# A change to a kernel

A Trainium2 kernel in raw Bass. Each change is traced through the code before it is run; then its result is given, and at the end why.

## The inputs

From the reference program:

~~~python
D_MODEL = 1024
BATCH = 1
SEQ = 512
DEPTH = 1
LRU_WIDTH = 1024
LRU_BLOCKS = 16
LRU_BLOCK_W = LRU_WIDTH // LRU_BLOCKS
CONV_WIDTH = 4
LRU_C = 8.0
HEAD_DIM = 64
N_Q_HEADS = 16
N_KV_HEADS = 4
Q_PER_KV = N_Q_HEADS // N_KV_HEADS
ATTN_WIDTH = N_Q_HEADS * HEAD_DIM
KV_WIDTH = N_KV_HEADS * HEAD_DIM
WINDOW = 128
BLOCK = 128
ROPE_THETA = 10000.0
D_FF = 2816
MACARON_SCALE = 0.5
NORM_EPS = 1e-6
MASK_VALUE = -1e30
IN_WIDTH = 2 * LRU_WIDTH + ATTN_WIDTH + 2 * KV_WIDTH + 2 * D_MODEL
IN_SPLITS = (
    LRU_WIDTH,
    2 * LRU_WIDTH,
    2 * LRU_WIDTH + ATTN_WIDTH,
    2 * LRU_WIDTH + ATTN_WIDTH + KV_WIDTH,
    2 * LRU_WIDTH + ATTN_WIDTH + 2 * KV_WIDTH,
    2 * LRU_WIDTH + ATTN_WIDTH + 2 * KV_WIDTH + D_MODEL,
)
DEPTH_2 = 2
GRID_W = 64
CTX_LEN = 256
N_EVEN = (DEPTH_2 + 1) // 2
N_ODD = DEPTH_2 // 2
EPS = 1e-6
FOURIER_GROUPS = 4
FOURIER_GROUP_DIM = 128
FOURIER_WIDTH = FOURIER_GROUPS * FOURIER_GROUP_DIM
CONV_GROUPS = 4
CONV_WIDTH_2 = 512
CONV_K = 3
def setup_inputs(seed=0):
    out = dict(first_inputs(seed))
    for name, value in second_inputs(seed + 1).items():
        if name != "x":
            out[name + "_2"] = value
    return out
def setup_inputs(seed=0):
    import zlib
    import numpy as np
    out = dict(_drawn_inputs(seed))
    spreads = {}
    factors = {'lru_b_a': 8.0,
     'lru_b_x': 8.0,
     'attn_sinks': 4.373,
     'ffn2_post_g': 2.977,
     'ctx_2': 4.66,
     'b_mod_2': 4.467,
     'norm_mix_g_2': 6.726,
     'norm_ffn_g_2': 35.295,
     'q_norm_g_2': 64.0,
     'k_norm_g_2': 64.0,
     'sink_logit_2': 8.0,
     'b_router_g_2': 64.0,
     'b_router_e_2': 64.0}
    for name, (base, spread) in spreads.items():
        noise = np.random.default_rng([zlib.crc32(name.encode()), seed]).standard_normal(out[name].shape)
        drawn = base * np.exp(spread * noise) if base else spread * noise
        out[name] = __import__('jax').numpy.asarray(drawn.astype(out[name].dtype))
    for name, factor in factors.items():
        out[name] = (out[name] * factor).astype(out[name].dtype)
    return out
~~~

## The kernel

This version passes the check below. Parts that the changes do not touch are left out, as marked.

~~~python
from contextlib import ExitStack
import numpy as np
import concourse.bass as bass
from concourse import mybir
F32 = mybir.dt.float32
F32R = mybir.dt.float32r
I32 = mybir.dt.int32
U32 = mybir.dt.uint32
ACT = mybir.ActivationFunctionType
ALU = mybir.AluOpType
AX = mybir.AxisListType
P = 128
D = 1024
KT = D // P
S = 512
C = 256
SC = S + C
FF = 2816
FT = FF // P
HD = 64
# ... lines 21 to 31 left out
SLOT = FT * P
CHUNK = 2 * KT * P
PIECE = KT * P
DOWN_PIECES = -(-SLOT // PIECE)
GU_ROUNDS = FF // P // 2
# ... lines 37 to 43 stand in the diff
TT = SC // P
LT = S // P
ZERO = 256
# ... lines 47 to 51 left out
HEADS = [8 * (j // 4) + j % 4 + 4 * s for j in range(PAIRS) for s in range(2)]
MOD_GROUPS = 2 * 6 * D // MODC // 2
# ... lines 54 to 56 left out
def dense_plan():
    rounds, loads, plan, at = 1, 0, {}, {"w": 0, "d": 0}
    for name, chunks, n in DENSE:
        kind = "d" if name.startswith("down") else "w"
        plan[name] = (rounds, loads, at[kind])
# ... lines 62 to 73 left out
    at, out = 0, {}
# ... lines 75 to 81 left out
def program(nc, d):
    ctx = ExitStack()
    with ctx:
        def sb(name, shape, dt=F32):
            return ctx.enter_context(nc.sbuf_tensor(name, shape, dt))
        def sem(name):
            return ctx.enter_context(nc.semaphore(name))
        plan = dense_plan()
# ... lines 90 to 98 left out
        w_low = [sb(f"w_low{s}", [P, SLOT], F32R) for s in range(2)]
# ... lines 100 to 102 left out
        w_high = sb("w_high", [P, 2, PIECE], F32R)
# ... lines 104 to 110 left out
        mod = sb("mod", [P, 2, 6, KT, 2])
# ... lines 112 to 124 left out
        def part(at, shape):
            n = int(np.prod(shape))
            assert at + n <= BIG, (at, shape)
            v = big[:, at:at + n]
            names = "abcd"[:len(shape)]
            return v.rearrange(f"p ({' '.join(names)}) -> p {' '.join(names)}",
                               **{c: x for c, x in zip(names, shape)}) if len(shape) > 1 else v
        ident, ones = const("ident"), const("ones")
        u1 = ar_u[:, 0:KT * S].rearrange("p (k t) -> p k t", k=KT)
        u2 = ar_u[:, :].rearrange("p (k t) -> p k t", k=KT)
# ... lines 135 to 146 left out
        flat = [v[:, :, :].rearrange("p k t -> p (k t)") for v in (act_high, act_low)]
# ... lines 148 to 160 left out
        qt2 = part(0, [KT, S])
        kt2 = part(KT * S, [2, SC])
        v2 = part(KT * S + 2 * SC, [TT, C])
        att2 = KT * S + 2 * SC + TT * C
# ... lines 165 to 171 left out
        u2_low = u_split[:, :].rearrange("p (k t) -> p k t", k=KT)
# ... lines 173 to 176 left out
        ring_at = 24 * SC - FT * S, FT * S - PIECE
        assert TT * 2 * P >= PIECE and 24 * SC + TT * 2 * P + DFT_AT["c_lat"][0] <= FT * S + ring_at[1]
        even_ring = [flat[1][:, a:a + PIECE] for a in ring_at]
        ffn_ring = [w_high[:, h, :] for h in range(2)]
        dft = part(24 * SC + TT * 2 * P, [DFT_AT["c_lat"][0]])
        csd = dft[:, 0:2 * P]
        c_ctx = dft[:, 2 * P:2 * P + 2 * C].rearrange("p (l t) -> p l t", l=2)
# ... lines 184 to 189 stand in the diff
        xT = part(m0 + D, [KT, MB])
        hsil = part(m0 + 2 * D, [EF])
        hmul = part(m0 + 2 * D + EF, [EF])
        hT = part(m0 + 3 * D, [EF // P, MB])
        ysb = part(m0 + 3 * D + EF, [EF])
        yrows = [[part((2 * t + x) * D, [D]) for x in range(2)] for t in range(TT)]
# ... lines 196 to 201 stand in the diff
        elog = part(rt + 456, [TT, NE])
        oh = [part(rt + 648 + 192 * n, [TT, NE]) for n in range(2)]
        both = part(rt + 1032, [TT, NE])
        rank = part(rt + 1224, [TT, NE])
        over = part(rt + 1416, [TT, NE])
        wr = part(rt + 1608, [KT, ROUTE])
# ... lines 208 to 220 left out
        bank = [ctx.enter_context(nc.psum_tensor(f"bank{i}", [P, 512], F32)) for i in range(8)]
        loaded = sem("loaded")
        lru_loaded, dft_loaded, wr_loaded = sem("lru_loaded"), sem("dft_loaded"), sem("wr_loaded")
        wload = [sem(f"wload{s}") for s in range(2)]
        full = [sem(f"full{j}") for j in range(4)]
        free = [sem(f"free{j}") for j in range(4)]
        phase_done = sem("phase_done")
        mod_load, mod_full, mod_free, mrow_ready, mod_turned = (sem(n) for n in ("mod_load", "mod_full", "mod_free", "mrow_ready", "mod_turned"))
        zeros_ready = sem("zeros_ready")
        sq_ready, ssum_ready, std_ready, u_ready = (sem(n) for n in ("sq_ready", "ssum_ready", "std_ready", "u_ready"))
        cond_ready, cxt_loaded = sem("cond_ready"), sem("cxt_loaded")
        wh_ready, wh_used, wl_ready = sem("wh_ready"), sem("wh_used"), sem("wl_ready")
        mh_ready, mu_ready, mx_ready = (sem(n) for n in ("mh_ready", "mu_ready", "mx_ready"))
        un_ready, uh_ready, ah_ready, act_ready = (sem(n) for n in ("un_ready", "uh_ready", "ah_ready", "act_ready"))
        xbr_ready, xc_ready, raw_ready = sem("xbr_ready"), sem("xc_ready"), sem("raw_ready")
        lin_full, lin_free = sem("lin_full"), sem("lin_free")
        gates_ready, decay_ready, msq_ready, mult_ready = (sem(n) for n in ("gates_ready", "decay_ready", "msq_ready", "mult_ready"))
        gate_ready = sem("gate_ready")
        rope_full, rope_free, rope_ready = sem("rope_full"), sem("rope_free"), sem("rope_ready")
        qsq_ready, qsum_full, qstd_ready, qn_ready = (sem(n) for n in ("qsq_ready", "qsum_full", "qstd_ready", "qn_ready"))
        q_staged, s_full, s_evac, max_ready = (sem(n) for n in ("q_staged", "s_full", "s_evac", "max_ready"))
        exp_ready, t_full, t_evac = (sem(n) for n in ("exp_ready", "t_full", "t_evac"))
# ... lines 243 to 249 stand in the diff
                           "up_full", "sg_ready", "h_ready", "htp_full", "ht_ready", "y_ready", "y_written", "y_last", "got0", "got1",
                           "sum_ready", "sum_tr", "sum_read", "w2_done")} for l in range(2)]
        mload = [[sem(f"mload{c}_{l}") for c in range(6)] for l in range(2)]
        mdone = [[sem(f"mdone{c}_{l}") for c in range(2)] for l in range(2)]
        yb_zeroed, stored = sem("yb_zeroed"), sem("stored")
# ... lines 255 to 267 left out
        def att_groups(second, n):
            lo, hi, _ = att_tiles(second, n)
# ... lines 270 to 272 left out
        ROUNDS = PAIRS // 2
# ... lines 274 to 394 left out
        def _(pe):
# ... lines 396 to 405 left out
            def turn_modulation(g):
                pe.wait_ge(mrow_ready, 1 + g)
                for t in range(4):
                    mm = nc.tensor.matmul(bank[6][:, 2 * t:2 * t + 2], mrow[:, t * P:(t + 1) * P], const("quads"), start=True, stop=True)
                mm.then_inc(mod_turned, 1)
            def dense(name, its, rhs, norm=None, after=None):
                r0, l0, _ = plan[name]
                with pe.Fori(0, its) as i:
                    for j in range(4):
                        s = j // 2
                        if j % 2 == 0:
                            pe.wait_ge(wload[s], 16 * l0 + 16 + i * 16)
                        pe.wait_ge(free[j], r0 + i)
                        for k in range(KT):
                            w = slot[s][:, (j % 2) * KT * P + k * P:(j % 2) * KT * P + (k + 1) * P]
                            m = rhs(j, k)
                            if j == 0:
                                normed(norm, k)
                            mm = nc.tensor.matmul(bank[j][:, 0:m.shape[1]], w, m, start=(k == 0), stop=(k == KT - 1))
                        mm.then_inc(full[j], 1)
                        if after:
                            after(i, j)
            def split_products(out, piece, low, high, ready, first, last, free_piece=True):
                n = len(high)
                for k in range(n):
                    if ready:
                        ready(k)
                    for part_of, flag in ((high, first and k == 0), (low, False)):
                        mm = nc.tensor.matmul(out, piece[0][k], part_of[k], start=flag, stop=False)
                if free_piece:
                    mm.then_inc(wh_used, 1)
                for k in range(n):
                    mm = nc.tensor.matmul(out, piece[1][k], high[k], start=False, stop=(last and k == n - 1))
                return mm
            def tiles_of(view, n):
                return [view[:, k * P:(k + 1) * P] for k in range(n)]
            def gate_up(n, mod, norm):
                r0, _, _ = plan[f"gu{n}"]
                w0 = PIECES_BEFORE[n]
                uh, ul = ([u[:, k, :] for k in range(KT)] for u in (u_high, u_low))
                with pe.Fori(0, GU_ROUNDS) as i:
                    for j in range(4):
                        s, h = j // 2, j % 2
                        pe.wait_ge(wl_ready, w0 + j + 1 + i * 4)
                        pe.wait_ge(free[j], r0 + i)
                        piece = tiles_of(w_high[:, h, :], KT), tiles_of(w_low[s][:, h * PIECE:(h + 1) * PIECE], KT)
                        split_products(bank[j][:, :], piece, ul, uh, (lambda k: normed(norm, k)) if j == 0 else None, True, True).then_inc(full[j], 1)
# ... lines 453 to 466 stand in the diff
                w0 = PIECES_BEFORE[n] + 4 * GU_ROUNDS
                with pe.Fori(0, 2) as i:
                    for t in range(4):
                        s, j = t % 2, (0, 2, 1, 3)[t]
                        pe.wait_ge(free[j], r0 + i)
                        for p in range(DOWN_PIECES):
# ... lines 473 to 478 stand in the diff
                        mm.then_inc(full[j], 1)
            def paired(name, its, low, high, ready):
                r0, _, _ = plan[name]
                w0 = PIECES_BEFORE[name]
                with pe.Fori(0, its) as i:
                    for s in range(2):
                        for j in range(4):
                            h = j // 2
                            a, n = ((0, S), (S, C))[j % 2]
                            if j % 2 == 0:
                                pe.wait_ge(wl_ready, w0 + 2 * s + h + 1 + i * 4)
                            pe.wait_ge(free[j], r0 + s + i * 2)
                            piece = tiles_of(even_ring[h], KT), tiles_of(w_low[s][:, h * PIECE:(h + 1) * PIECE], KT)
                            split_products(bank[j][:, 0:n], piece, [low[:, k, a:a + n] for k in range(KT)],
                                           [high[:, k, a:a + n] for k in range(KT)], ready if s + j == 0 else None, True, True,
                                           free_piece=j % 2).then_inc(full[j], 1)
            def norm_sum(u, context=False):
                n = norms[0]
                norms[0] += 1
                for k in range(KT):
                    pe.wait_ge(sq_ready, KT * n + k + 1)
                    mm = nc.tensor.matmul(bank[4][:, :], ones, u[:, k, 0:S], start=(k == 0), stop=(k == KT - 1))
                    if context:
                        mm = nc.tensor.matmul(bank[5][:, 0:C], ones, u[:, k, S:SC], start=(k == 0), stop=(k == KT - 1))
                mm.then_inc(ssum_ready, 1)
            def normed(n, k):
                if n:
                    pe.wait_ge(u_ready, KT * (n - 1) + k + 1)
            def ffn(n, n_norm):
                mod = (n - 1) * MOD_GROUPS
                for half in range(2):
                    modulate(mod, half)
# ... lines 511 to 517 stand in the diff
            def attend(second, u0, qs, sm, pT, yo, kt, v):
                def scores(i, m):
                    n, kv = m % LT, m // LT
                    lo, hi, _ = att_tiles(second, n)
                    at = 0 if second else 2 * (m % 2)
# ... lines 523 to 534 left out
                def spread(i, m, late=False):
# ... lines 536 to 538 left out
                    for g in range(2, groups) if late else range(min(groups, 2)):
                        at = groups_before(second, 0, m) + g
# ... lines 541 to 547 left out
                def values(i, m):
                    n, kv = m % LT, m // LT
                    lo, hi, _ = att_tiles(second, n)
# ... lines 551 to 562 left out
                def turn(i, m):
                    pe.wait_ge(y_norm, u0 + m + 3 + 8 * i)
                    nc.tensor.transpose(bank[6 + m % 2][:, P:2 * P], yo[:, m % 2, :], ident).then_inc(turn_full, 1)
                att_schedule(pe, [(2, spread), (0, scores), (2, spread_late), (3, values), (4, turn)], 4)
            def moe_layer(l):
# ... lines 568 to 577 stand in the diff
                        pe.wait_ge(q["xt_cp"], t)
                    for k in range(KT):
                        tr = nc.tensor.transpose(bank[k // 4][:, (k % 4) * P:(k % 4 + 1) * P], u2[:, k, t * P:(t + 1) * P], ident)
# ... lines 581 to 583 left out
                pe.wait_ge(q["onehot"], l + 1)
                for j in range(nt):
                    mm = nc.tensor.matmul(bank[4][0:NE, 0:2], both[:, j, :], ones[:, 0:2], start=(j == 0), stop=(j == nt - 1))
                mm.then_inc(q["counts"], 1)
                pe.wait_ge(q["nblk"], l + 1)
# ... lines 589 to 595 left out
                        mm = nc.tensor.matmul(bank[3][:, t * NE:(t + 1) * NE], ones if j < t else const("before"), both[:, j, :],
                                         start=(j == 0), stop=(j == t))
# ... lines 598 to 728 left out
            for g in range(4):
# ... lines 730 to 742 left out
                for t in range(2):
                    nc.tensor.matmul(bank[4][:, 0:C], ac[:, LT + t, 0:P], c_ctx[:, t, :], start=(t == 0), stop=False)
                    mm = nc.tensor.matmul(bank[4][:, 0:C], ac[:, LT + t, P:2 * P], s_ctx[:, t, :], start=False, stop=(t == 1))
                mm.then_inc(dft_full, 1)
            phase.end()
            paired("even_out", 2, y_low, y_high, lambda k: pe.wait_ge(mx_ready if k % 2 else mu_ready, (2 if k % 2 else 3) * KT + k // 2 + 1))
            phase.end()
# ... lines 750 to 773 stand in the diff
                    pe.wait_ge(qsq_ready, x + 1)
                    if x > 0:
# ... lines 776 to 778 left out
                if x - ROPE_LAG in ROTATED:
                    pe.wait_ge(qn_ready, x - ROPE_LAG + 1)
                    pe.wait_ge(rope_free, 10 + ROTATED.index(x - ROPE_LAG) + 1)
                    nc.tensor.matmul(bank[6][:, :], const("swap2"), HEAD_TILES[x - ROPE_LAG], start=True, stop=True).then_inc(rope_full, 1)
# ... lines 783 to 790 left out
        def _(act):
            phase = Phase(act)
            norms = [0]
            def squares(src, u, a=0, last=True, after=None):
                for k in range(KT):
# ... lines 796 to 798 left out
                    if last:
                        i.then_inc(sq_ready, 1)
            def std(context=False):
# ... lines 802 to 804 left out
                if context:
                    i = nc.scalar.activation(rs[:, S:SC], bank[5][:, 0:C], ACT.Sqrt, bias=const("eps"), scale=1.0 / D)
                i.then_inc(std_ready, 1)
            def shifts(l, which, n_norm, context):
                for k in range(KT):
                    act.wait_ge(un_ready, KT * (n_norm - 6) + k + 1)
                    for st, a, n in ((0, 0, S), (1, S, C))[:1 + context]:
                        i = nc.scalar.activation(u2[:, k, a:a + n], u2[:, k, a:a + n], ACT.Identity, bias=mod[:, l, 3 * which, k, st:st + 1])
                    i.then_inc(u_ready, 1)
            def before_norm(name, its, order=(0, 1, 2, 3)):
                r0 = plan[name][0]
                with act.Fori(0, its) as i:
                    for n, j in enumerate(order):
                        act.wait_ge(full[j], r0 + 1 + i)
                        nc.scalar.activation(f[:, bass.ds(4 * i + n, 1), :].rearrange("p a t -> p (a t)"), bank[j][:, :], ACT.Copy)
                        nc.scalar.activation(u1[:, bass.ds(4 * i + n, 1), :].rearrange("p a t -> p (a t)"), bank[j][:, :],
                                             ACT.Square).then_inc(free[j], 1)
                act.drain().then_inc(sq_ready, KT)
            def evacuate(name, its, dst, n=S):
                r0 = plan[name][0]
                with act.Fori(0, its) as i:
                    for j in range(4):
                        act.wait_ge(full[j], r0 + 1 + i)
                        nc.scalar.activation(dst(4 * i + j), bank[j][:, 0:n], ACT.Copy).then_inc(free[j], 1)
            def high(s, at, ring, load, used, rings=ffn_ring):
                if load is not None:
                    act.wait_ge(wload[s], load)
# ... lines 832 to 839 stand in the diff
                r0, l0, _ = plan[name]
                w0 = PIECES_BEFORE[name]
# ... lines 842 to 853 left out
            def ffn(n):
                w0 = PIECES_BEFORE[n]
                r0, l0, _ = plan[f"gu{n}"]
                halves = [slice(h * PIECE, (h + 1) * PIECE) for h in range(2)]
# ... lines 858 to 891 left out
            def attend(second, u0, qs, sm, pT, yo):
                def exps(i, m):
# ... lines 894 to 896 left out
                    for s in range(2):
                        nc.scalar.activation(sm[:, m % 4, s, 0:per * P], sm[:, m % 4, s, 0:per * P], ACT.Exp,
                                             bias=st[:, 4 + s:5 + s], accum_out=st[:, 6 + s:7 + s])
                    nc.scalar.activation(st[:, 8:10], st[:, 10:12], ACT.Exp)
                    act.drain().then_inc(exp_ready, 1)
                def copies(i, m, late=False):
                    per, groups = att_groups(second, m % LT)
                    for g in range(2, groups) if late else range(min(groups, 2)):
                        at = groups_before(second, 0, m) + g
                        w = min(4, 2 * per - 4 * g) * P
                        act.wait_ge(t_full, groups_before(second, i, m) + g + 1)
                        nc.scalar.activation(pT[:, m % 2, 4 * g * P:4 * g * P + w], bank[4 + at % 2][:, 0:w],
                                             ACT.Copy).then_inc(t_evac, 1)
                def copies_late(i, m):
                    copies(i, m, late=True)
                def outputs(i, m):
                    n, kv = m % LT, m // LT
                    act.wait_ge(turn_full, u0 + m + 3 + 8 * i)
                    nc.scalar.activation(f[:, bass.ds(4 * kv + i, 1), n * P:(n + 1) * P].rearrange("p a t -> p (a t)"),
                                         bank[6 + m % 2][:, P:2 * P], ACT.Copy).then_inc(o_evac, 1)
                att_schedule(act, [(2, copies), (1, exps), (2, copies_late), (4, outputs)], 4)
            def moe_layer(l):
# ... lines 919 to 924 stand in the diff
                    row = row_bufs[t % len(row_bufs)]
                    act.wait_ge(q["xt_tr"], t + 1)
                    if t > 0 and t % len(row_bufs) == 0:
                        act.wait_ge(q["xt_out"], 16 * t)
                    nc.scalar.activation(row[:, 0:512], bank[0][:, :], ACT.Copy)
                    nc.scalar.activation(row[:, 512:D], bank[1][:, :], ACT.Copy).then_inc(q["xt_cp"], 1)
# ... lines 931 to 934 left out
                act.wait_ge(q["eexp_in"], l + 1)
# ... lines 936 to 1075 left out
            for g in range(4):
                if g > 0:
                    act.wait_ge(dft_full, g)
                for h in range(3):
                    act.wait_ge(ac_full, 3 * g + h + 1)
                    nc.scalar.activation(ac[:, 2 * h:2 * h + 2, :], bank[h][:, :], ACT.Copy).then_inc(ac_ready, 1)
                act.wait_ge(dft_full, g + 1)
                nc.scalar.activation(yt[:, g, 0:S], bank[3][:, :], ACT.Copy)
                nc.scalar.activation(yt[:, g, S:SC], bank[4][:, 0:C], ACT.Copy).then_inc(dft_evac, 1)
            phase.end()
            paired_first("even_out")
            for k in range(KT):
                nc.scalar.activation(y_high[:, k, :], yt[:, k, :], ACT.Copy).then_inc(mh_ready, 1)
            paired_highs("even_out", 2)
            phase.end()
            squares(cxt[:, :, :], u2, S, last=False)
# ... lines 1092 to 1104 stand in the diff
                if x == KT:
                    act.drain()
# ... lines 1107 to 1112 stand in the diff
                    if x < 4:
                        a, n = ((0, S), (S, C))[j % 2]
                        dst = kt2[:, j // 2, a:a + n]
                    else:
                        a, t = ((0, 2), (2, 2), (4, 1), (5, 1))[j]
                        dst, n = v2[:, a:a + t, :], t * C
                    nc.scalar.activation(dst, bank[j][:, 0:n], ACT.Copy).then_inc(free[j], 1)
# ... lines 1120 to 1135 left out
        def _(dve):
# ... lines 1137 to 1145 left out
            def pre_norm(g, u):
                rsqrt(S)
                for k in range(KT):
                    nc.vector.scalar_tensor_tensor(u[:, k, :], lat[:, k, :], g[:, k:k + 1], rs[:, 0:S], ALU.mult,
                                                   ALU.mult).then_inc(u_ready, 1)
            def post_norm(g):
                for k in range(KT):
                    nc.vector.scalar_tensor_tensor(f[:, k, :], f[:, k, :], g[:, k:k + 1], rs[:, 0:S], ALU.mult, ALU.mult)
                    dve.drain()
                    nc.vector.tensor_tensor(lat[:, k, :], lat[:, k, :], f[:, k, :], ALU.add).then_inc(u_ready, 1)
            def mod_norm(l, which, context, shift=False):
                rsqrt(SC if context else S)
                for k in range(KT):
                    parts = [(0, lat, 0, S)] + ([(1, cxt, S, C)] if context else [])
                    for st, src, a, n in parts:
                        i = nc.vector.scalar_tensor_tensor(u2[:, k, a:a + n], src[:, k, :], amod[:, l, which, st, k:k + 1],
                                                       rs[:, a:a + n], ALU.mult, ALU.mult)
                    if shift:
                        dve.drain()
                        for st, src, a, n in parts:
                            i = nc.vector.tensor_scalar(u2[:, k, a:a + n], u2[:, k, a:a + n], mod[:, l, 3 * which, k, st:st + 1], None,
                                                        ALU.add)
                    i.then_inc(u_ready if shift else un_ready, 1)
            def modulation_rows(g):
                dve.wait_ge(mod_full, 3 + g * 2)
                dve.wait_ge(mod_turned, 1 + g)
                nc.vector.tensor_copy(mrow, bank[5][:, :]).then_inc(mrow_ready, 1)
            def modulation(g):
                dve.wait_ge(mod_turned, 2 + g)
                nc.vector.tensor_tensor(modf[:, bass.ds(8 * g, 8)], bank[6][:, 0:8], bm[:, bass.ds(8 * g, 8)], ALU.add).then_inc(mod_free, 1)
            def ffn(n, pre, post):
                mod = (n - 1) * MOD_GROUPS
# ... lines 1178 to 1242 left out
            def moe_layer(l):
# ... lines 1244 to 1249 left out
                def first_max(dst, cand, src, best, desc, n):
# ... lines 1251 to 1255 left out
                    nc.vector.tensor_tensor(dst, cand, bc(scal[:, 11, 0:nt], n), ALU.is_equal)
                    dve.drain()
                sc = lambda x: scal[:, x, 0:nt]
# ... lines 1259 to 1266 stand in the diff
                dve.drain().then_inc(q["gexp_in"], 1)
                dve.wait_ge(q["gexp"], l + 1)
                over_last(sc(1), gev, ALU.add)
# ... lines 1270 to 1486 left out
            for l in range(2):
                for w, g in ((0, "norm_mix"), (1, "norm_ffn")):
                    for st in range(2):
                        nc.vector.scalar_tensor_tensor(amod[:, l, w, st, :], mod[:, l, 3 * w + 1, :, st], 1.0,
                                                       vec(g)[:, l * KT:(l + 1) * KT], ALU.add, ALU.mult)
            dve.drain()
            mod_norm(0, 0, True, shift=True)
            phase.end()
            w2 = vec("conv_w2")
            for t in range(4):
                bt, ct, ht, yc = pt[:, 4 + t, :], pt[:, 8 + t, :], pt[:, 12 + t, :], yt[:, 4 + t, :]
                nc.vector.tensor_tensor(ct, ct, ht, ALU.mult)
# ... lines 1499 to 1501 left out
                for a, n in ((0, S), (S, C)):
# ... lines 1503 to 1509 left out
            def gated_add(name, l, its, context):
                r0 = plan[name][0]
                g1 = mod[:, l, 2, :, :].rearrange("p k c -> p (k c)")
                with dve.Fori(0, its) as i:
                    for j in range(4):
                        dve.wait_ge(full[j], r0 + 1 + i)
                        if context:
                            k, st = 2 * i + j // 2, j % 2
                        else:
                            k, st = 4 * i + j, 0
# ... lines 1520 to 1523 left out
                        nc.vector.scalar_tensor_tensor(xv, bank[j][:, 0:n], small[:, 64 + j:65 + j], xv, ALU.mult,
                                                       ALU.add).then_inc(free[j], 1)
            for k in range(1, KT, 2):
                dve.wait_ge(mh_ready, 3 * KT + k + 1)
                nc.vector.tensor_tensor(y_low[:, k, :], yt[:, k, :], y_high[:, k, :].bitcast(F32), ALU.subtract).then_inc(mx_ready, 1)
            gated_add("even_out", 0, 4, True)
            phase.end()
            mod_norm(0, 1, True)
            moe_layer(0)
            mod_norm(1, 0, True)
            for x in range(len(HEAD_TILES) + ROPE_LAG):
                if x < len(HEAD_TILES):
                    a, n = HEAD_TILES[x], HEAD_TILES[x].shape[1]
                    dve.wait_ge(qstd_ready, x + 1)
                    nc.vector.reciprocal(tmp[:, 2 + x % 2, 0:n], tmp[:, 2 + x % 2, 0:n])
                    dve.drain()
# ... lines 1540 to 1552 left out
        def _(pool):
# ... lines 1554 to 1589 left out
            def low(s, at, ring, count, rings=ffn_ring):
                pool.wait_ge(wh_ready, count)
                nc.gpsimd.tensor_tensor(w_low[s][:, at], slot[s][:, at], rings[ring][:, 0:at.stop - at.start].bitcast(F32),
                                        ALU.subtract).then_inc(wl_ready, 1)
# ... lines 1594 to 1650 left out
            w0 = PIECES_BEFORE["merge"]
            halves = [slice(h * PIECE, (h + 1) * PIECE) for h in range(2)]
            for h in range(2):
                low(0, halves[h], h, w0 + h + 1)
            for k in range(KT):
                pool.wait_ge(mh_ready, KT + k + 1)
                nc.gpsimd.tensor_tensor(u1_low[:, k, :], u1[:, k, :], u1_high[:, k, :].bitcast(F32), ALU.subtract).then_inc(mu_ready, 1)
            with pool.Fori(0, KT - 1) as i:
                for j in range(4):
                    low(1 if j < 2 else 0, halves[j % 2], j % 2, w0 + j + 3 + i * 4)
            for h in range(2):
                low(1, halves[h], h, w0 + MERGE_PIECES - 1 + h)
            phase.end()
            ffn(2)
            paired_lows("even_in", 4, u2, u2_low, u2_high, 2 * KT)
# ... lines 1666 to 1671 stand in the diff
            phase.end()
            moe_layer(1)
# ... lines 1674 to 1732 left out
    order = np.concatenate([np.arange(h * HD, (h + 1) * HD) for h in HEADS])
    w_in, w_in2, qkv = x["w_in"][0], x["w_in_even_2"][0], x["w_qkv_2"][0]
# ... lines 1735 to 1777 left out
~~~

## The check

Each version is built for the chip and then run in the instruction-level simulator with its race detector on. The run must end, and the outputs must be finite and agree with the reference within bounds. A version can fail by a data race, a semaphore race, a deadlock, NaN or inf, wrong values, a read of memory that it has not written, or a refusal by the build. The simulator fills memory that was never written with NaN and refuses most reads of bytes that still belong to an earlier tile. The race detector takes semaphore waits and drains, with what follows from them, as order. Queue order serves between TensorE's matmuls and transposes, except in the row-tile case below; on another engine it does not order a compute instruction's write after an earlier compute instruction's read, whatever the distance. It also counts as data races, when nothing orders them, two engines on one PSUM bank and 32-partition quadrant, reads included; two matmuls from different row tiles of one tiling mode into one bank and quadrant; and two Pool instructions in which different Q7 cores both read or both write the same 16 partitions, the cores being counted from each operand's start partition. A wait on an engine's compute instruction covers its earlier compute instructions. Most reads of SBUF or PSUM bytes last written under another tensor's name are refused, padding included.

## Change 1, to the kernel above

~~~diff
--- before.py
+++ after.py
@@ -37,7 +37,7 @@
 FFN_PIECES = 4 * GU_ROUNDS + KT * DOWN_PIECES
 MERGE_PIECES = 4 * KT
 PIECES_BEFORE, _n = {}, 0
-for _name, _pieces in ((1, FFN_PIECES), ("mixer", 2 * KT), ("merge", MERGE_PIECES), (2, FFN_PIECES), ("even_in", 2 * KT), ("even_out", KT)):
+for _name, _pieces in ((1, FFN_PIECES), ("mixer", 2 * KT), ("merge", MERGE_PIECES), (2, FFN_PIECES), ("even_in", 2 * KT), ("even_out", KT), ("qkv", KT + 4)):
     PIECES_BEFORE[_name] = _n
     _n += _pieces
 ROUTE = NG + NE
@@ -184,6 +184,8 @@
         s_ctx = dft[:, 2 * P + 2 * C:2 * P + 4 * C].rearrange("p (l t) -> p l t", l=2)
         c_lat = ar_f[:, 0:4 * S].rearrange("p (l t) -> p l t", l=4)
         s_lat = tmp[:, :, :]
+        assert att2 <= FT * S and KT * SC <= ring_at[0]
+        h_high, h_low = flat[1][:, 0:KT * SC].rearrange("p (k t) -> p k t", k=KT), u2_low
         wslot = [part(2048 * c, [2048]) for c in range(6)]
         m0 = 6 * 2048
         xg = part(m0, [D])
@@ -196,6 +198,7 @@
         row_bufs = [xg] + [part(m0 + 4 * D + EF + n * D, [D]) for n in range(2)]
         rt = m0 + 7 * D + EF
         lg = part(rt, [TT, ROUTE])
+        lgT = part(m0 + D, [SC])
         ge = part(rt + 216, [TT, NG])
         gsel = part(rt + 240, [TT, NG])
         ecand = part(rt + 264, [TT, NE])
@@ -243,7 +246,7 @@
         o_full, y_norm, turn_full, o_evac = (sem(n) for n in ("o_full", "y_norm", "turn_full", "o_evac"))
         ac_full, ac_ready, dft_full, dft_evac, conv_ready = (sem(n) for n in ("ac_full", "ac_ready", "dft_full", "dft_evac", "conv_ready"))
         mrg_ready = sem("mrg_ready")
-        routing = {n: sem(n) for n in ("logits", "gexp_in", "gexp", "eexp_in", "eexp", "onehot", "counts", "nblk", "starts", "cmp",
+        routing = {n: sem(n) for n in ("lg_full", "lg_copied", "logits", "gexp_in", "gexp", "eexp_in", "eexp", "onehot", "counts", "nblk", "starts", "cmp",
                                        "exp_row", "expert", "ranks", "tab_in", "tab_full", "table")}
         moe = [routing | {n: sem(f"{n}_{l}") for n in
                           ("xt_tr", "xt_cp", "xt_out", "gathered", "xt_full", "xt_ready", "gate_full",
@@ -453,14 +456,14 @@
                         if j < 2:
                             modulate(mod + i, j)
                     turn_modulation(mod + i)
-            def split_dense(name, its, w0, parts, ready):
+            def split_dense(name, its, w0, parts, ready, rings=ffn_ring):
                 r0, _, _ = plan[name]
                 with pe.Fori(0, its) as i:
                     for j in range(4):
                         s, h = j // 2, j % 2
                         pe.wait_ge(wl_ready, w0 + j + 1 + i * 4)
                         pe.wait_ge(free[j], r0 + i)
-                        piece = tiles_of(w_high[:, h, :], KT), tiles_of(w_low[s][:, h * PIECE:(h + 1) * PIECE], KT)
+                        piece = tiles_of(rings[h], KT), tiles_of(w_low[s][:, h * PIECE:(h + 1) * PIECE], KT)
                         split_products(bank[j][:, :], piece, *parts[j], ready[j], True, True).then_inc(full[j], 1)
             def down(n):
                 r0, _, _ = plan[f"down{n}"]
@@ -473,6 +476,7 @@
                             at, ring = down_piece(t, p)
                             pe.wait_ge(wl_ready, w0 + DOWN_PIECES * t + p + 1 + i * (4 * DOWN_PIECES))
                             ks = range(at.start // P, at.stop // P)
+                            pe.wait_ge(act_ready, 1 + FT * (n - 1) + ks.stop)
                             piece = tiles_of(w_high[:, ring, :], len(ks)), tiles_of(w_low[s][:, at], len(ks))
                             mm = split_products(bank[j][:, :], piece, [act_low[:, k, :] for k in ks], [act_high[:, k, :] for k in ks],
                                                 None, p == 0, p == DOWN_PIECES - 1)
@@ -511,7 +515,6 @@
                 norm_sum(u1)
                 turn_modulation(mod)
                 gate_up(n, mod + 1, n_norm)
-                pe.wait_ge(act_ready, 1 + FT * n)
                 down(n)
                 norm_sum(u1)
                 phase.end()
@@ -568,10 +571,14 @@
                 q, nt = moe[l], TILES_OF[l]
                 pe.wait_ge(wr_loaded, 16 * (l + 1))
                 for k in range(KT):
-                    normed(8 + 2 * l, k)
-                    for t in range(nt):
-                        mm = nc.tensor.matmul(bank[2 + t][:, 0:ROUTE], u2[:, k, t * P:(t + 1) * P], wr[:, k, :],
-                                              start=(k == 0), stop=(k == KT - 1))
+                    normed(8 + l, k)
+                    mm = nc.tensor.matmul(bank[2][0:ROUTE, :], wr[:, k, :], u2[:, k, 0:S], start=(k == 0), stop=(k == KT - 1))
+                    if nt == TT:
+                        mm = nc.tensor.matmul(bank[3][0:ROUTE, 0:C], wr[:, k, :], u2[:, k, S:SC], start=(k == 0), stop=(k == KT - 1))
+                mm.then_inc(q["lg_full"], 1)
+                pe.wait_ge(q["lg_copied"], l + 1)
+                for t in range(nt):
+                    mm = nc.tensor.transpose(bank[4][:, t * ROUTE:(t + 1) * ROUTE], lgT[0:ROUTE, t * P:(t + 1) * P], ident[0:ROUTE, 0:ROUTE])
                 mm.then_inc(q["logits"], 1)
                 def rows(t):
                     if t > 0:
@@ -750,24 +757,31 @@
             norm_sum(u2, context=True)
             moe_layer(0)
             norm_sum(u2, context=True)
-            dense("q2", 2, lambda j, k: u2[:, k, 0:S], norm=9)
-            r0, l0, _ = plan["kv2"]
+            w0 = PIECES_BEFORE["qkv"]
+            split_dense("q2", 2, w0, [[[v[:, k, 0:S] for k in range(KT)] for v in (h_low, h_high)]] * 4,
+                        [lambda k: pe.wait_ge(mu_ready, 3 * KT + KT // 2 + k + 1), None, None, None], even_ring)
+            r0 = plan["kv2"][0]
             def keys(j):
+                h = j // 2
                 a, n = ((0, S), (S, C))[j % 2]
-                for k in range(KT):
-                    mm = nc.tensor.matmul(bank[j][:, 0:n], slot[0][:, (j // 2) * KT * P + k * P:(j // 2) * KT * P + (k + 1) * P],
-                                          u2[:, k, a:a + n], start=(k == 0), stop=(k == KT - 1))
-                mm.then_inc(full[j], 1)
+                if j % 2 == 0:
+                    pe.wait_ge(wl_ready, w0 + KT + h + 1)
+                piece = tiles_of(even_ring[h], KT), tiles_of(w_low[0][:, h * PIECE:(h + 1) * PIECE], KT)
+                split_products(bank[j][:, 0:n], piece, [h_low[:, k, a:a + n] for k in range(KT)],
+                               [h_high[:, k, a:a + n] for k in range(KT)], None, True, True, free_piece=j % 2).then_inc(full[j], 1)
             def values(j):
+                if j == 0:
+                    pe.wait_ge(wl_ready, w0 + KT + 4)
                 for at, t in enumerate(((0, 1), (2, 3), (4,), (5,))[j]):
+                    out, tok = bank[j][:, at * C:(at + 1) * C], slice(t * P, (t + 1) * P)
                     for k in range(KT):
-                        mm = nc.tensor.matmul(bank[j][:, at * C:(at + 1) * C], u2[:, k, t * P:(t + 1) * P], slot[1][:, k * C:(k + 1) * C],
-                                              start=(k == 0), stop=(k == KT - 1))
+                        wh = even_ring[k // 4][:, (k % 4) * C:(k % 4 + 1) * C]
+                        nc.tensor.matmul(out, h_high[:, k, tok], wh, start=(k == 0), stop=False)
+                        nc.tensor.matmul(out, h_high[:, k, tok], w_low[1][:, k * C:(k + 1) * C], start=False, stop=False)
+                        mm = nc.tensor.matmul(out, h_low[:, k, tok], wh, start=False, stop=(k == KT - 1))
                 mm.then_inc(full[j], 1)
             for x in range(len(HEAD_TILES) + ROPE_LAG):
                 if x < 8:
-                    if x % 4 == 0:
-                        pe.wait_ge(wload[x // 4], 16 * (l0 + 1))
                     pe.wait_ge(free[x % 4], r0 + x // 4)
                     (keys, values)[x // 4](x % 4)
                 if x < len(HEAD_TILES):
@@ -832,8 +846,8 @@
                 if used is not None:
                     act.wait_ge(wh_used, used)
                 nc.scalar.activation(rings[ring][:, 0:at.stop - at.start], slot[s][:, at], ACT.Copy).then_inc(wh_ready, 1)
-            def paired_first(name):
-                _, l0, _ = plan[name]
+            def paired_first(name, stream=None):
+                _, l0, _ = plan[stream or name]
                 for h in range(2):
                     high(0, slice(h * PIECE, (h + 1) * PIECE), h, 16 * (l0 + 1), PIECES_BEFORE[name] - 1 + h, even_ring)
             def paired_highs(name, its, evac=None):
@@ -919,6 +933,11 @@
                 q, nt = moe[l], TILES_OF[l]
                 act.dma_start(wr, d["wr"][l]).then_inc(wr_loaded, 16)
                 shifts(l, 1, 8 + 2 * l, nt == TT)
+                act.wait_ge(q["lg_full"], l + 1)
+                i = nc.scalar.activation(lgT[0:ROUTE, 0:S], bank[2][0:ROUTE, :], ACT.Copy)
+                if nt == TT:
+                    i = nc.scalar.activation(lgT[0:ROUTE, S:SC], bank[3][0:ROUTE, 0:C], ACT.Copy)
+                i.then_inc(q["lg_copied"], 1)
                 act.wait_ge(q["gexp_in"], l + 1)
                 nc.scalar.activation(ge[:, 0:nt, :], ge[:, 0:nt, :], ACT.Exp).then_inc(q["gexp"], 1)
                 def rows(t):
@@ -1092,13 +1111,26 @@
             squares(lat[:, :, :], u2)
             std(context=True)
             moe_layer(0)
+            paired_first("qkv", "q2")
             squares(cxt[:, :, :], u2, S, last=False)
             squares(lat[:, :, :], u2)
             std(context=True)
-            shifts(1, 0, 9, True)
-            evacuate("q2", 2, lambda x: qt2[:, bass.ds(x, 1), :].rearrange("p a t -> p (a t)"))
+            for k in range(KT):
+                act.wait_ge(un_ready, KT * 3 + k + 1)
+                for st, a, n in ((0, 0, S), (1, S, C)):
+                    i = nc.scalar.activation(h_high[:, k, a:a + n], u2[:, k, a:a + n], ACT.Identity, bias=mod[:, 1, 0, k, st:st + 1])
+                i.then_inc(mh_ready, 1)
+            r0, l0, _ = plan["q2"]
+            w0 = PIECES_BEFORE["qkv"]
+            with act.Fori(0, 2) as i:
+                for j in range(4):
+                    s, nxt = (1, 0) if j < 2 else (0, 1)
+                    high(s, halves[j % 2], j % 2, 16 * (l0 + 1 + nxt) + i * 16, w0 + j + 1 + i * 4, even_ring)
+                    act.wait_ge(full[j], r0 + 1 + i)
+                    nc.scalar.activation(qt2[:, bass.ds(4 * i + j, 1), :].rearrange("p a t -> p (a t)"), bank[j][:, :],
+                                         ACT.Copy).then_inc(free[j], 1)
             act.drain()
-            r0 = plan["kv2"][0]
+            r0, l0, _ = plan["kv2"]
             def head_squares(x):
                 if x > 1:
                     act.wait_ge(qsum_full, x - 1)
@@ -1107,6 +1139,8 @@
                 nc.scalar.activation(tmp[:, x % 2, 0:HEAD_TILES[x].shape[1]], HEAD_TILES[x], ACT.Square).then_inc(qsq_ready, 1)
             head_squares(0)
             for x in range(len(HEAD_TILES)):
+                if x in (1, 3):
+                    high(1, halves[x // 2], x // 2, 16 * (l0 + 1), w0 + KT + x // 2 + 1, even_ring)
                 if x < 8:
                     j = x % 4
                     act.wait_ge(full[j], r0 + 1 + x // 4)
@@ -1259,8 +1293,7 @@
                 lgv, gev, gsv, elv, ecv = lg[:, 0:nt, :], ge[:, 0:nt, :], gsel[:, 0:nt, :], elog[:, 0:nt, :], ecand[:, 0:nt, :]
                 dve.wait_ge(q["logits"], l + 1)
                 rb = vec("route_b")[:, l * TT * ROUTE:l * TT * ROUTE + nt * ROUTE]
-                for t in range(nt):
-                    nc.vector.tensor_tensor(lgv[:, t, :], bank[2 + t][:, 0:ROUTE], rb[:, t * ROUTE:(t + 1) * ROUTE], ALU.add)
+                nc.vector.tensor_tensor(lgv.rearrange("p t r -> p (t r)"), bank[4][:, 0:nt * ROUTE], rb, ALU.add)
                 dve.drain()
                 over_last(sc(0), lgv[:, :, 0:NG], ALU.max)
                 nc.vector.tensor_tensor(gev, lgv[:, :, 0:NG], bc(sc(0), NG), ALU.subtract)
@@ -1666,6 +1699,20 @@
             phase.end()
             paired_lows("even_out", 2, yt, y_low, y_high, 3 * KT, step=2)
             moe_layer(0)
+            w0 = PIECES_BEFORE["qkv"]
+            for h in range(2):
+                low(0, halves[h], h, w0 + h + 1, even_ring)
+            for k in range(KT):
+                pool.wait_ge(mh_ready, 4 * KT + k + 1)
+                for st, a, n in ((0, 0, S), (1, S, C)):
+                    i = nc.gpsimd.scalar_tensor_tensor(h_low[:, k, a:a + n], u2[:, k, a:a + n], mod[:, 1, 0, k, st:st + 1],
+                                                       h_high[:, k, a:a + n].bitcast(F32), ALU.add, ALU.subtract)
+                i.then_inc(mu_ready, 1)
+            with pool.Fori(0, 2) as i:
+                for j in range(4):
+                    low(1 if j < 2 else 0, halves[j % 2], j % 2, w0 + j + 3 + i * 4, even_ring)
+            for h in range(2):
+                low(1, halves[h], h, w0 + KT + 3 + h, even_ring)
             phase.end()
             attend(32, qt2, att_views(att2, 5 * P)[0])
             phase.end()
~~~

### Trace

1. The hunks in diff order.
- `PIECES_BEFORE` gains "qkv" with `KT + 4` = 12 pieces.
- `h_high` is `flat[1][:, 0:6144]` and `h_low` is `u2_low`. `lgT` is `part(m0 + D, [SC])`, columns 13312 to 14080.
- New semaphores are `lg_full` and `lg_copied`.
- `split_dense` takes `rings`.
- `down` waits on `act_ready` per piece, and the whole wait in `ffn` goes.
- The router forms transposed logits in banks 2 and 3, copies them on ACT and turns them into bank 4. `normed(8 + 2 * l)` becomes `8 + l`.
- The PE's q2, keys and values use split products.
- `paired_first` takes a stream.
- ACT gains the logit copies, the `h_high` writes, a q2 loop and two late `high` calls.
- DVE adds the route bias in one instruction.
- Pool gains the lows and `h_low`.

2. Piece counters. Even_out has 8 pieces. q2 has 2 trips of 4, w0+1 to w0+8; keys take w0+9 and w0+10, values w0+11 and w0+12. `paired_first("qkv", "q2")` waits for `wh_used` at w0-1 and w0, which are the earlier users of rings 0 and 1. In the ACT loop at i=0, j=0 piece w0+3 waits for w0+1; at j=2 piece w0+5 waits for w0+3; at i=1, j=3 piece w0+10 waits for w0+8. Each is the previous occupant of its ring. Keys free with `free_piece=j % 2`, at j=1 and j=3, giving w0+9 and w0+10, exactly what `w0 + KT + x // 2 + 1` awaits at x=1 and 3. Values free nothing, and no later piece in the list waits for them.

3. Slot loads. At i=0, j<2 the wait is slot 1 at 16(l0+1); at j>=2 it is slot 0 at 16(l0+2). At i=1, j>=2 it becomes 16(l0+3), the kv2 load if kv2 follows two q2 loads. The loader's lines are left out. If it still releases a slot on `full`, that implies `wl_ready` for the piece, after which both ACT and Pool have read the slot.

4. Can w_low be overwritten early? Piece w0+5 refills `w_low[0]` half 0, last read for w0+1. Pool waits for `wh_ready` w0+5, which ACT gives after `wh_used` w0+3, on a PE matmul later than all products of w0+1. Piece w0+11 refills `w_low[1]` after `wh_used` w0+9, later than q2's last piece in PE order. Ring reuse is also ordered against Pool: PE waits for `wl_ready` before the matmul that increments `wh_used`.

5. Deadlock in q2? ACT at i=1, j=3 needs `wh_used` w0+8. PE's piece w0+8 needs `free[3]` from trip 0 and `wl_ready` w0+8; Pool's low needs `wh_ready` w0+8, which ACT gave at i=1, j=1. Pool makes all of `h_low` before its loop, after lows for pieces 1 and 2, so PE's first k-waits can be met. This closes.

6. Deadlock in the head loop? ACT at x=1 waits for PE's keys(1), which PE runs at the start of x=1; PE's printed wait at x=0 after keys(0) is `qsq_ready` 1, met by `head_squares(0)` before ACT's loop. ACT at x=3 likewise waits for keys(3). The `high` for w0+12 comes before ACT waits for `full[3]`, so values(0)'s wait for w0+12 can be met. Some PE waits here are left out; the printed ones form no cycle.

7. Counts of mh, mu, un and u. Even_out's reader waits at `3 * KT + k + 1`, so `mh_ready` stands at 4*KT before qkv. Even_out's PE lambda uses `mu_ready` up to 3*KT+4, matching `3 * KT + KT // 2 + k + 1`. `un_ready` at 3*KT+k+1 is the fourth such norm; layer 1's `shifts` with `8 + 2 * l` still waits at 4*KT. The QKV norm no longer increments `u_ready`, so layer 1's router is the ninth in that count: `normed(9)` waits at 64+k+1, which agrees.

8. Who writes and reads h? ACT writes both halves of `h_high` tile k after DVE's `un_ready`, then increments. Pool reads `u2`, `mod` and `h_high` after that and writes `h_low`; PE waits for Pool per k. Pool's operands are all SBUF, 128 partitions, and each core touches its own 16. The formula (u2 + shift) - high is the residual wanted. Nothing printed writes `u2` again before the phase ends. The Trainium skill names no bar to this operation on that engine.

9. Do the regions collide? The ring formula suggests that `flat[1]` begins at column 11264 of `big`, although that line is left out. Then `h_high` is 11264 to 17408, ring 0 is 18432 to 19456, and ring 1 is 21504 to 22528. qt2, kt2 and v2 end at 7168. Ring 1 overlaps router scratch such as `wr`. Can ACT's `paired_first`, straight after `moe_layer(0)`, overtake DVE's last MoE reads? The next printed ACT instructions are `squares` of `cxt` and `lat` with no printed wait, which need DVE's additions finished; the earlier version had them directly after `moe_layer(0)`, so an order at its end is implied though not printed. A router constant kept in that scratch from layer 0 into layer 1 would be lost; lines 208 to 220 are left out, so this stays a small doubt.

10. The router. The matmul writes [36, 512] into bank 2 and [36, 256] into bank 3; each fits a bank. `lg_full` sits on the last matmul; ACT then copies, and PE waits for `lg_copied` before turning. Each transpose takes [36, 128] with a 36 by 36 identity and gives [128, 36] in bank 4; six fill 216 columns. Bank 4 held the norm sum, which ACT's `std` read before the copies. Counts reuse bank 4 only after `onehot`, given by DVE after its read. Ranks reuse bank 3 after `lg_copied`. In layer 1 nt is 4, so only bank 2 and columns 0 to 512 of `lgT` are read, and those are written.

11. `lgT` lies on `xT`. `xT` is filled later from token transposes that PE issues after reading `lgT`. In layer 0 the even phase ended before. In layer 1 the attention phase lies between. PE only reads the 36 partitions that ACT wrote, under the same name.

12. `down`. The last piece has `ks.stop` 22, so its wait equals the old `1 + FT * n`. Earlier pieces wait for 1+FT(n-1)+8 and +16. This is safe if one engine raises `act_ready` in k order and the extra 1 comes first; those lines are left out. Looser waits cannot add a deadlock, and banks remain guarded by `free[j]`.

13. Values layout. Slot 1 holds k*256 columns; ring k//4, offset (k%4)*256 matches halves of 1024. The second group in a bank starts after the first is complete; per the Trainium skill's PSUM page `first_mm` clears bits and not data, so the first half stays.

14. Weighing. No printed line shows a fault. The riskiest new access is ACT's overwrite of ring 0 while Pool or PE may still read it; `act.wait_ge(wh_used, used)` with the counts of step 2 closes it. The remaining doubts are hidden scratch lifetimes, the `act_ready` order and the Pool instruction's acceptance. The forecast is a pass; a data race ranks next.

Verdict before the run: it passes the check (chance of passing: 71 in 100).

### Result

The version was refused by the build.

~~~text
ValueError: I-10479: Engine Pool is invalid for TensorScalarPtr instruction. Must be DVE. A scalar_tensor_tensor runs only on the Vector engine (DVE), and the compiler refuses the program. Use nc.vector.scalar_tensor_tensor
  line 1821, in kernel: program(nc, d)
  line 1585, in program: @block.gpsimd
  line 1708, in _: i = nc.gpsimd.scalar_tensor_tensor(h_low[:, k, a:a + n], u2[:, k, a:a + n], mod[:, 1, 0, k, st:st + 1],
~~~

## Trying a fix

Steps 8 and 14 touch this instruction, and step 14 left its acceptance in doubt, but step 8 judged it free of any bar, so the fault was not found. The message refuses `nc.gpsimd.scalar_tensor_tensor` at line 1708: Pool is invalid for TensorScalarPtr, and only DVE may run it. Change 1 set this off by making `h_low` on Pool in one instruction, (u2 + shift) - `h_high`. The older Pool lows are plain `tensor_tensor` subtractions. No other printed Pool line has the slip. A repair on DVE must form the same residual after DVE's norm and ACT's `h_high`, and still raise `mu_ready` once per k. DVE, right after `mod_norm(1, 0, True)`, suits: it keeps the single instruction. An ACT shift of `u2` in place, with Pool subtracting, would need another ACT pass and an order between its read and its write of `u2`.

~~~diff
--- before.py
+++ after.py
@@ -1565,4 +1565,10 @@
             moe_layer(0)
             mod_norm(1, 0, True)
+            for k in range(KT):
+                dve.wait_ge(mh_ready, 4 * KT + k + 1)
+                for st, a, n in ((0, 0, S), (1, S, C)):
+                    i = nc.vector.scalar_tensor_tensor(h_low[:, k, a:a + n], u2[:, k, a:a + n], mod[:, 1, 0, k, st:st + 1],
+                                                       h_high[:, k, a:a + n].bitcast(F32), ALU.add, ALU.subtract)
+                i.then_inc(mu_ready, 1)
             for x in range(len(HEAD_TILES) + ROPE_LAG):
                 if x < len(HEAD_TILES):
@@ -1703,10 +1709,4 @@
             for h in range(2):
                 low(0, halves[h], h, w0 + h + 1, even_ring)
-            for k in range(KT):
-                pool.wait_ge(mh_ready, 4 * KT + k + 1)
-                for st, a, n in ((0, 0, S), (1, S, C)):
-                    i = nc.gpsimd.scalar_tensor_tensor(h_low[:, k, a:a + n], u2[:, k, a:a + n], mod[:, 1, 0, k, st:st + 1],
-                                                       h_high[:, k, a:a + n].bitcast(F32), ALU.add, ALU.subtract)
-                i.then_inc(mu_ready, 1)
             with pool.Fori(0, 2) as i:
                 for j in range(4):
~~~

DVE accepts the instruction. Its wait on `mh_ready` covers ACT's write and, through `un_ready`, DVE's own write of `u2`. ACT needs nothing from this loop before it raises `mh_ready`, so no cycle forms. `mu_ready` keeps its counts, and Pool's earlier increments come before DVE's through even_out's `full`. Pool's ring work is guarded by `wh_ready`. The remaining risk is a hidden scratch overlap or race that the refused build never reached; a pass is more likely. Chance of passing: 72 in 100.

The patched version passed the check.

The run confirms that the program builds and passes the check with the residual on DVE; the patched version was not run on a chip. The patch cures the fault: the same instruction stands on an engine that accepts it, and `mu_ready` still rises once per k. It gives up Pool's share of this work: DVE now forms `h_low`, before its head loop. No other printed place needs mending.

## Why change 1 failed

A `scalar_tensor_tensor` runs only on the Vector engine. The rule comes from the build's message, and neither semaphores nor memory contents play a part in it.

Before the change, the printed part of the kernel used the operation only as `nc.vector.scalar_tensor_tensor`. Its printed Pool arithmetic, in `low` and the merge loop, was `nc.gpsimd.tensor_tensor` with `ALU.subtract`, which takes no pointer scalar such as `mod[:, 1, 0, k, st:st + 1]`.

On a chip. The build refuses this version, so no program exists and nothing reaches a chip.

The trace in hindsight. Step 8 went wrong. It checks the order of accesses, the memory space, the partitions and the arithmetic, and then takes the operation as allowed on Pool without a line or a rule that allows it. Step 14's "No printed line shows a fault" is false too, since the refused line is printed in the diff. Step 14 even lists "the Pool instruction's acceptance" among the remaining doubts, yet ranks a data race next after a pass.

The printed code gave a warning, though not the rule: every other printed `scalar_tensor_tensor` is on `nc.vector`, and the new line was the only printed Pool arithmetic with a per-partition pointer scalar. That made a refusal the first risk to rank; the exact ban is known from the message.

The worry in step 9 about ring 1 and router scratch, and the one in step 12 about the order of `act_ready`, named no fault that showed. The patched version left those parts as they were and passed.

To carry over. When a change puts a `scalar_tensor_tensor` on Pool, expect the build to refuse it: it belongs on the Vector engine. Check the engine of each new instruction before its semaphores, and treat a form that the kernel prints only on another engine as an open build risk.
